# A change to a kernel

A Trainium2 kernel in Tile. Each change is traced through the code before it is run; then its result is given, and at the end why.

## The inputs

From the reference program:

~~~python
D_MODEL = 1024
BATCH = 1
SEQ = 256
DEPTH = 2
GRID_W = 64
CTX_LEN = 256
MLA_HEADS = 8
MLA_NOPE = 64
MLA_ROPE = 32
MLA_V = 64
MLA_QK = MLA_NOPE + MLA_ROPE
MLA_Q_LORA = 384
MLA_KV_LORA = 256
NA_HEADS = 8
NA_HEAD_DIM = 64
NA_WIDTH = NA_HEADS * NA_HEAD_DIM
NA_WIN_ROWS = 8
NA_WIN_COLS = 16
RW_HEADS = 8
RW_HEAD_DIM = 64
RW_WIDTH = RW_HEADS * RW_HEAD_DIM
RW_DECAY_LORA = 64
RW_ICLR_LORA = 64
RW_GATE_LORA = 128
RW_GN_EPS = 64e-5
RW_IN = 3 * RW_WIDTH + 2 * RW_DECAY_LORA + 2 * RW_ICLR_LORA + RW_GATE_LORA
N_BRANCHES = 3
IN_SIZES = (MLA_Q_LORA, MLA_KV_LORA, MLA_ROPE, NA_WIDTH, NA_WIDTH, NA_WIDTH, RW_IN, N_BRANCHES * D_MODEL)
IN_WIDTH = sum(IN_SIZES)
FFN_DENSE = 2816
N_EXPERTS = 8
TOP_K = 2
FFN_EXPERT = 3584
MOE_BLOCK = 128
N_DENSE = (DEPTH + 1) // 2
N_MOE = DEPTH // 2
Q_BLOCK = 128
ROPE_BASE = 10000.0
NORM_EPS = 1e-6
kernel_name = "hybrid_mla_natten_rwkv7_moe_dit_block"
~~~

The reference program's inputs, by name, type and shape:

~~~text
x: float32 [1, 256, 1024]
c: float32 [1, 1024]
ctx: float32 [1, 256, 1024]
c_ctx: float32 [1024]
mod_w: float32 [2, 1024, 6144]
mod_b: float32 [2, 6144]
norm1_g: float32 [2, 1024]
norm2_g: float32 [2, 1024]
w_in: float32 [2, 1024, 7200]
mla_cq_g: float32 [2, 384]
mla_wuq: float32 [2, 384, 768]
mla_ckv_g: float32 [2, 256]
mla_wukv: float32 [2, 256, 1024]
mla_qn_g: float32 [2, 96]
mla_kn_g: float32 [2, 96]
mla_wo: float32 [2, 512, 1024]
na_qn_g: float32 [2, 64]
na_kn_g: float32 [2, 64]
na_rpb: float32 [2, 8, 15, 31]
na_wo: float32 [2, 512, 1024]
rw_mu: float32 [2, 2, 1920]
rw_w0: float32 [2, 2, 512]
rw_w2: float32 [2, 2, 64, 512]
rw_a0: float32 [2, 2, 512]
rw_a2: float32 [2, 2, 64, 512]
rw_g2: float32 [2, 128, 512]
rw_kk: float32 [2, 512]
rw_ka: float32 [2, 512]
rw_rk: float32 [2, 8, 64]
rw_ln_g: float32 [2, 512]
rw_ln_b: float32 [2, 512]
rw_wo: float32 [2, 512, 1024]
w_out: float32 [2, 1024, 1024]
ffn_w1: float32 [1, 1024, 2816]
ffn_w3: float32 [1, 1024, 2816]
ffn_w2: float32 [1, 2816, 1024]
moe_router: float32 [1, 1024, 8]
moe_w1: float32 [1, 8, 1024, 3584]
moe_w3: float32 [1, 8, 1024, 3584]
moe_w2: float32 [1, 8, 3584, 1024]
~~~

## The kernel

This version passes the check below. Parts that the changes do not touch are left out, as marked.

~~~python
import math
from collections import deque
from itertools import chain, cycle
from contextlib import ExitStack, contextmanager
import numpy as np
import concourse.bass as bass
import concourse.tile as tile
from concourse import mybir
F32 = mybir.dt.float32
F32R = mybir.dt.float32r
I32 = mybir.dt.int32
AF = mybir.ActivationFunctionType
OP = mybir.AluOpType
AX = mybir.AxisListType
PSUM = bass.MemoryType.PSUM
D, KT, SEQ, CTX, T = 1024, 8, 256, 256, 512
# ... lines 17 to 45 left out
COLS = {}
# ... lines 47 to 55 left out
for _n, _s in (("id", 128), ("ones", 2), ("sel", 8), ("bd", 128), ("mam", 256), ("scanm", 512), ("tri", 128),
               ("iota", 128), ("lt8", 64), ("rope", 128), ("hs", 34), ("hst", 256), ("fold", 8)):
# ... lines 58 to 61 left out
def consts():
# ... lines 63 to 67 left out
    put("id", np.eye(128))
# ... lines 69 to 88 left out
    hs = np.zeros((128, 34))
    hs[p, 2 + p // 64] = 1.0
    put("hs", hs)
    put("hst", np.tile(np.concatenate([hs[:, 2:], hs[:, :32]]).T, (4, 1)))
# ... lines 93 to 101 left out
def prep(x, c, ctx, c_ctx, mod_w, mod_b, norm1_g, norm2_g, w_in,
# ... lines 103 to 116 left out
        one = np.ones(32, np.float32)
# ... lines 118 to 128 left out
    for l in range(2):
        w = w_in[l].reshape(KT, 128, -1)
        flat.append(np.concatenate([w[:, :, o:o + s].transpose(1, 0, 2).reshape(-1) for _, o, s in WIN]))
# ... lines 132 to 156 left out
class Kern:
    def __init__(s, ctx, tc, I, O, dbg=None):
        s.ctx, s.tc, s.nc, s.I, s.O, s.dbg = ctx, tc, tc.nc, I, O, dbg or {}
# ... lines 160 to 174 left out
        with s.tc.tile_pool(name=name, bufs=1) as sp, s.tc.tile_pool(name="ps" + name, bufs=1, space=PSUM) as pp:
# ... lines 176 to 180 left out
    def t(s, shape, tag, bufs, dt=F32, pool=None):
        s.n += 1
        return (pool or s.sp).tile(shape, dt, name=f"{tag}_{s.n}", tag=tag, bufs=bufs)
# ... lines 184 to 194 left out
    def ps(s, tag="mm"):
        s.n += 1
        pool, n = s.banks[tag]
        return pool.tile([128, 512], F32, name=f"p{tag}_{s.n}", tag="p" + tag, bufs=n)
# ... lines 199 to 201 left out
    def mark(s, label):
        if s.marks is not None:
            i = s.nc.cur_bb.bb.instructions
            s.marks.append((label, i[-1].name if len(i) else "I-0"))
    def c(s, n, w=None):
        o, k = CST[n]
        return s.cst[:, o:o + (w or k)]
    def col(s, l, n, i=0, k=1):
        o, _ = COLS[n]
        return s.cols[l][:, o + i:o + i + k]
    def setup(s, x):
# ... lines 213 to 227 left out
        s.id = s.c("id")
# ... lines 229 to 239 left out
    def split(s, src, k, w, cut=4, eng=None):
# ... lines 241 to 243 left out
        (eng or nc.sync).dma_start(raw, src)
        out = []
        for a in range(0, k, cut):
            b = min(cut, k - a)
            hi = s.wp.tile([128, b, w], F32R, name=f"whi{s.n}_{a}", tag="whi", bufs=3)
            lo = s.wp.tile([128, b, w], F32R, name=f"wlo{s.n}_{a}", tag="wlo", bufs=3)
            nc.scalar.activation(hi, raw[:, a:a + b], AF.Copy)
# ... lines 251 to 253 left out
    def pair(s, full, shape, tag, bufs=1, pool=None, out=None):
        nc = s.nc
        if out is None:
            out = s.t(shape, tag + "h", bufs, F32R, pool), s.t(shape, tag + "l", bufs, F32R, pool)
        hi, lo = out
        nc.scalar.activation(hi, full, AF.Copy)
        nc.vector.tensor_tensor(lo, full, hi.bitcast(F32), OP.subtract)
        return hi, lo
    def mm3(s, out, a, b, first, last):
# ... lines 263 to 265 left out
        nc.tensor.matmul(out, a[1], b[0], start=False, stop=last)
    def modulation(s, l, rounds):
# ... lines 268 to 271 left out
        for r in rounds:
# ... lines 273 to 291 left out
            nc.scalar.activation(row, acc, AF.Copy)
            tp = s.ps(tag="md")
            for q in range(4):
                nc.tensor.matmul(tp[:, 8 * q:8 * q + 8], row[:, 128 * q:128 * q + 128], s.c("sel"), start=(q == 0),
                                 stop=(q == 3), skip_group_check=True)
# ... lines 297 to 304 left out
    def square(s, xk):
# ... lines 306 to 311 left out
        if s.sq_n == KT:
            for tt in range(t0 // 128, 4):
                nc.tensor.matmul(s.sq_p[:, tt:tt + 1], s.sq_acc[:, 128 * tt:128 * tt + 128], s.c("ones", 1),
                                 start=tt == t0 // 128, stop=True, skip_group_check=True)
    def squares_end(s):
        a = s.sq_t0 // 128
        s.rs = s.t([128, 4], "rsx", 2, pool=s.cp)
        s.rstd(s.sq_p[:, a:4], s.rs[:, a:], D)
# ... lines 320 to 322 left out
    def norm_rows(s):
        t0 = s.sq_t0
        rb = s.ps()
        for tt in range(t0 // 128, 4):
            s.nc.tensor.matmul(rb[:, 128 * tt:128 * tt + 128], s.rs[:, tt:tt + 1].to_broadcast([128, 128]), s.id,
                               start=(tt == t0 // 128), stop=True, skip_group_check=True)
        return rb
    def norm_scale(s, l, gain, sc):
        A = s.t([128, 2, KT], "smallA", 2, pool=s.cp)
# ... lines 332 to 337 left out
    def norm(s, l, x, u, A, sh, t0=0):
        nc = s.nc
        rb = s.norm_rows()
        hi, lo = s.big("H", F32R), s.big("L", F32R)
        for k in range(KT):
# ... lines 343 to 351 left out
            else:
# ... lines 353 to 355 left out
                nc.scalar.activation(hi[:, k, t0:], v[:, t0:], AF.Copy)
                (nc.gpsimd if k < 6 else nc.vector).tensor_tensor(lo[:, k, t0:], v[:, t0:], hi[:, k, t0:].bitcast(F32), OP.subtract)
        return hi, lo
    def norm_first(s, x):
# ... lines 360 to 363 left out
        A = s.norm_scale(0, "n1", 1)
        hi, lo = s.big("H", F32R), s.big("L", F32R)
# ... lines 366 to 372 left out
    def norm_last(s, x, rb):
        nc = s.nc
        A = s.A
        F = s.big("H")
# ... lines 377 to 380 left out
    def serve(s, l, t0, extra):
# ... lines 382 to 390 left out
        def part(q):
            if q is None or len(q[2]) == KT:
# ... lines 393 to 396 left out
            nc.scalar.activation(hi, raw[:, k:k + 4], AF.Copy)
# ... lines 398 to 403 left out
        while q is not None:
            name, _, W = q
# ... lines 406 to 420 left out
        for _ in extra:
# ... lines 422 to 426 left out
    def shift(s, l, name, acc, t0):
# ... lines 428 to 430 left out
        nc.scalar.activation(z[:, t0:], acc[:, t0:], AF.Copy, scale=s.zc[l][:, i:i + 1])
# ... lines 432 to 449 left out
        k2 = s.cp.tile([128, 4], F32, name=f"kc2{l}")
        nc.vector.tensor_scalar(k2, s.col(l, "ka", 0, 4), 0.5, None, op0=OP.mult)
        k1 = s.cp.tile([128, 4], F32, name=f"kc1{l}")
        nc.vector.tensor_scalar(k1, k2, -1.0, 1.0, op0=OP.mult, op1=OP.add)
        s.kc1[l], s.kc2[l] = k1, k2
    def rw_common(s, l):
        nc = s.nc
        s.rw_derived(l)
        s.share()
        for tag, n in (("z", 6), ("kk", 2), ("lora", 1), ("kds", 1)):
# ... lines 460 to 468 stand in the diff
    def tmp(s, n=T):
        return s.t([128, n], "t2", 5)
    def rw_front(s, l, f, t0y):
        V, A, PE = s.nc.vector, s.nc.scalar, s.nc.tensor
        k = [s.need(f"k{2 * f + i}") for i in range(2)]
        kk = []
        st = s.ps(tag="rw")
        for i in range(2):
            q = s.t([128, T], "kk", 2)
            V.tensor_scalar(q, k[i], s.col(l, "kk", 2 * f + i), None, op0=OP.mult)
            sq = s.tmp()
            A.activation(sq, q, AF.Square)
            PE.matmul(st[32 * i:32 * i + 32], s.c("hs")[:, 2:], sq, start=True, stop=True)
# ... lines 482 to 488 left out
        for i in range(2):
            p = s.ps(tag="rw")
            PE.matmul(p, s.c("hst", 128)[32 * i:32 * i + 32], rt[32 * i:32 * i + 32], start=True, stop=True)
            V.tensor_tensor(kk[i], kk[i], p, OP.mult)
        v = [s.need(f"v{2 * f + i}") for i in range(2)]
        VN = s.piece(2, 1024 * f, 4, 256)
        for j in range(2):
            p = s.ps(tag="rw")
            for u in range(2):
                for i in range(2):
                    tt = 2 * j + u
                    PE.transpose(p[:, u * 256 + i * 128:u * 256 + i * 128 + 128], v[i][:, tt * 128:tt * 128 + 128], s.id)
            A.activation(VN[:, 2 * j:2 * j + 2, :].rearrange("p a b -> p (a b)"), p, AF.Copy)
            yield 0.5
        r = [s.need(f"r{2 * f + i}") for i in range(2)]
        s.F = k, kk, v, r, VN
    def rw_half(s, l, f, t0y):
        nc, V, A, PE, G = s.nc, s.nc.vector, s.nc.scalar, s.nc.tensor, s.nc.gpsimd
        c8 = lambda a: a.rearrange("p (c t) -> p c t", t=64)
        if not f:
            yield from s.rw_front(l, f, t0y)
        k, kk, v, r, VN = s.F
        KR, BK, bonus = {}, {}, []
        lora = s.t([128, 2, 256], "lora", 1)
        nc.sync.dma_start(lora, s.I["lora"][l, :, 0:2, 256 * f:256 * f + 256])
# ... lines 514 to 520 stand in the diff
            for d in range(2):
                KR[d, i] = kr = KRt[:, 2 * i + d]
                BK[d, i] = bk = BKt[:, 2 * i + d]
                acc = s.ps(tag="rw")
                PE.matmul(acc, lora[64 * d:64 * d + 64, 0, i * 128:i * 128 + 128], s.wd[64 * d:64 * d + 64, :], start=True,
                          stop=True)
                lw = s.tmp()
                A.activation(lw, acc, AF.Tanh, bias=s.h0[l][:, 4 * d + hp:4 * d + hp + 1], scale=0.5)
                acc2 = s.ps(tag="rw")
                PE.matmul(acc2, lora[64 * d:64 * d + 64, 1, i * 128:i * 128 + 128], s.ad[64 * d:64 * d + 64, :], start=True,
                          stop=True)
                ta = s.tmp()
                A.activation(ta, acc2, AF.Tanh, bias=s.h0[l][:, 8 + 4 * d + hp:9 + 4 * d + hp], scale=0.5)
                V.tensor_scalar(lw, lw, -0.5 * DEC, -0.5 * DEC, op0=OP.mult, op1=OP.add)
                cum = s.tmp()
                V.tensor_tensor_scan(cum, s.c("scanm"), lw, 0.0, OP.mult, OP.add)
                if d:
                    V.tensor_tensor(lw, lw, cum, OP.subtract)
                    V.tensor_tensor(c8(lw), c8(lw), c8(cum)[:, :, 63:64].to_broadcast([128, 8, 64]), OP.add)
                    cum = lw
                P, iP = s.tmp(), s.tmp()
                A.activation(P, cum, AF.Exp)
# ... lines 543 to 549 stand in the diff
                    V.tensor_tensor(kr[:, :, 0, 1:64], q8[:, :, 1:64], P8[:, :, 0:63], OP.mult)
                e = 63 - e
                V.tensor_copy(kr[:, :, 0, e:e + 1], q8[:, :, e:e + 1])
                c0 = t0y // 64
# ... lines 554 to 564 stand in the diff
                    kd0 = kd
                yield s.W["prep"]
            u = s.tmp()
            V.scalar_tensor_tensor(u[:, t0y:], kd0[:, t0y:], s.col(l, "rk", hp), r[i][:, t0y:], op0=OP.mult, op1=OP.mult)
            pb = s.ps(tag="rw")
            PE.matmul(pb[:, t0y:], s.c("bd"), u[:, t0y:], start=True, stop=True)
            bn = s.t([128, T], "bonus", 2)
            V.tensor_tensor(bn[:, t0y:], pb[:, t0y:], v[i][:, t0y:], OP.mult)
            bonus.append(bn)
        if not f:
            s.todo[:0] = ["k2", "k3", "v2", "v3", "r2", "r3"]
        AB = s.piece(1, 0, 32, 64)
        for q in range(4):
            i, hh = divmod(q, 2)
            p = s.ps(tag="rw")
# ... lines 580 to 588 stand in the diff
        for g in range(4):
            b = g % 2
            sl = slice(32 * g, 32 * g + 32)
            V.transpose(X[sl].rearrange("p r c -> p c r"), AB[sl, :, 32 * b:32 * b + 32].rearrange("p i c -> p c i"))
        V.memset(X.rearrange("p r c -> p (r c)")[:, 0:1024:33], 1.0)
        pr = s.piece(2, 2048, 1024)
        for t in range(2, 32):
            w = pr[:, 0:t * t].rearrange("p (j q) -> p j q", j=t)
            V.tensor_tensor(w, X[:, t:t + 1, 0:t].to_broadcast([128, t, t]), X[:, 0:t, 0:t].rearrange("p q j -> p j q"), OP.mult)
            V.tensor_reduce(X[:, t, 0:t], w, AX.X, OP.add)
            yield s.W["inv"] * (0.4 + t * t / 480.0)
        TT = s.piece(1, 2048, 32, 64)
        s.nc.gpsimd.memset(TT[32:64, :, 0:32], 0.0)
        s.nc.gpsimd.memset(TT[64:96, :, 32:64], 0.0)
        NT = s.piece(2, 1024 * (3 if f else 1), 32, 32)
        for g in range(4):
            d, b = divmod(g, 2)
            sl = slice(32 * g, 32 * g + 32)
            view = (X[sl], X[sl].rearrange("p r c -> p c r"))
            V.transpose(TT[sl, :, 32 * b:32 * b + 32].rearrange("p i c -> p c i"), view[d])
            if b == d:
                V.transpose(NT[sl].rearrange("p i c -> p c i"), view[1 - d])
        W = s.piece(2, 2048, 32, 32)
        for j in range(2):
            p = s.ps(tag="rw")
            for q in range(16):
                i = 16 * j + q
                o = slice(32 * q, 32 * q + 32)
                PE.matmul(p[0:32, o], AB[32:64, i, 0:32], TT[32:64, i, 32:64], start=(q == 0), stop=(q == 15), skip_group_check=True)
                PE.matmul(p[64:96, o], AB[96:128, i, 0:32], NT[96:128, i, :], start=(q == 0), stop=(q == 15), skip_group_check=True)
            A.activation(W[0:32, 16 * j:16 * j + 16, :].rearrange("p a b -> p (a b)"), p[0:32], AF.Copy)
            V.tensor_copy(W[64:96, 16 * j:16 * j + 16, :].rearrange("p a b -> p (a b)"), p[64:96])
            p = s.ps(tag="rw")
            for q in range(16):
                i = 16 * j + q
                o = slice(32 * q, 32 * q + 32)
                PE.matmul(p[0:32, o], NT[0:32, i, :], W[0:32, i, :], start=(q == 0), stop=(q == 15), skip_group_check=True)
                PE.matmul(p[96:128, o], W[64:96, i, :], TT[64:96, i, 0:32], start=(q == 0), stop=(q == 15), skip_group_check=True)
            yield s.W["merge"]
            A.activation(TT[0:32, 16 * j:16 * j + 16, 32:64], p[0:32].rearrange("p (a b) -> p a b", b=32), AF.Copy)
            V.tensor_copy(TT[96:128, 16 * j:16 * j + 16, 0:32], p[96:128].rearrange("p (a b) -> p a b", b=32))
        Y = s.piece(2, 1024 * old, 4, 256)
        HO = [slice(0, 64), slice(64, 128)]
        chunk = lambda n: (n, 3 - n if n < 4 else 11 - n)
        width = lambda n: 128 if 64 * n >= t0y else 64
        def inner(n, st):
            ch, wd = chunk(n), width(n)
            p = [s.ps(tag="rw") for _ in range(2)]
            for i in range(2):
                for d in range(2):
                    o = (2 * i + d) * wd
                    for hh in range(2):
                        PE.matmul(p[hh][:, o:o + wd], BK[d, i][HO[hh], ch[d]].rearrange("p a b -> p (a b)"),
                                  KR[d, i][HO[hh], ch[d]].rearrange("p a b -> p (a b)")[:, :wd], start=(o == 0), stop=(o == 3 * wd),
                                  skip_group_check=True)
            for hh in range(2):
                st["am", hh] = p[hh]
        def mask(n, hh, st):
            wd = width(n)
            am = s.t([128, 2, 2, 128], "am", 4)
# ... lines 649 to 668 stand in the diff
            for i in range(2):
                for d in range(2):
                    o = (2 * i + d) * 128
# ... lines 672 to 760 stand in the diff
                w = next(front, None)
                if w:
                    yield w * s.W["front"]
        for w in front:
            yield w * s.W["front"]
        s.R = dict(Y=Y, bonus=bonus)
    def rw_out(s, l, f, R, t0):
        nc, V, A, PE = s.nc, s.nc.vector, s.nc.scalar, s.nc.tensor
        a = t0 // 128
        n = 4 - a
        y = R["Y"].rearrange("p a (h v) -> p (a h) v", h=4)[:, 4 * a:]
        g = 4 * n
        st = s.t([128, 3, 16], "gst", 2)
        V.tensor_reduce(st[:, 0, :g], y, AX.X, OP.add)
        V.tensor_scalar(st[:, 0, :g], st[:, 0, :g], 1.0 / 64, None, op0=OP.mult)
        V.tensor_tensor(y, y, st[:, 0, :g].unsqueeze(2).to_broadcast([128, g, 64]), OP.subtract)
# ... lines 777 to 781 left out
        V.tensor_tensor(y, y, st[:, 2, :g].unsqueeze(2).to_broadcast([128, g, 64]), OP.mult)
        for i in range(2):
            hp = 2 * f + i
            p = s.ps(tag="rw")
            for tt in range(a, 4):
                PE.transpose(p[:, 128 * tt:128 * tt + 128], R["Y"][:, tt, 128 * i:128 * i + 128], s.id)
            yt = s.tmp()
            V.tensor_scalar(yt[:, t0:], p[:, t0:], s.col(l, "lng", hp), s.col(l, "lnb", hp), op0=OP.mult, op1=OP.add)
            V.tensor_tensor(yt[:, t0:], yt[:, t0:], R["bonus"][i][:, t0:], OP.add)
            pg = s.ps(tag="rw")
# ... lines 792 to 801 left out
    def spill(s, l, name, acc, w, t0, func=AF.Copy, scale=1.0):
        st = s.t([128, T], "stage", 2, pool=s.so)
        s.nc.scalar.activation(st[:w, t0:], acc[:w, t0:], func, scale=scale)
        s.store(l, name, st, w, t0, s.nc.scalar)
    def store(s, l, name, st, w=128, t0=0, eng=None):
# ... lines 807 to 813 left out
    def token_rstd(s, p, col, sqs, n, t0, out):
        nc = s.nc
        first = True
        for i, sq in enumerate(sqs):
            for tt in range(t0 // 128, 4):
                nc.tensor.matmul(p[:, col + tt:col + tt + 1], sq[:, 128 * tt:128 * tt + 128], s.c("ones", 1), start=first,
                                 stop=True, skip_group_check=True)
# ... lines 821 to 823 left out
    def latent(s, l, name, k, t0):
        nc = s.nc
        P, sqs = [], []
        for i in range(k):
# ... lines 828 to 835 left out
            pr = (s.t([128, T], "yh", 5, F32R), s.t([128, T], "yl", 5, F32R))
            P.append(s.pair(c[:, t0:], None, None, out=(pr[0][:, t0:], pr[1][:, t0:])) and pr)
        rs = s.t([128, 4], "rs4", 2)
        s.token_rstd(s.ps(tag="tp"), 0, sqs, 128 * k, t0, rs)
        return P, rs
    def head96(s, l, N, tt0, which, O):
        nc, V, A, PE = s.nc, s.nc.vector, s.nc.scalar, s.nc.tensor
        rope = s.c("rope").rearrange("p (a c d) -> p a c d", a=2, c=2)
        g = s.qs[l][:96, 0:1] if which == 0 else s.col(l, "kn")[:96, :]
        st = s.t([128, 4, 8], "st8", 2)
# ... lines 846 to 851 left out
        for tt in range(tt0, 4):
            X = N[:, tt]
            V.tensor_tensor(X, X, st[:, tt].unsqueeze(2).to_broadcast([128, 8, 96]), OP.mult)
            tl = X[:, :, 64:96]
            V.tensor_tensor(tl, tl, s.ropeg[:, 32 * which:32 * which + 32].unsqueeze(1).to_broadcast([128, 8, 32]), OP.mult)
            if tt >= 2:
# ... lines 858 to 860 left out
                for f in range(2):
                    for x in range(2):
                        V.tensor_tensor(u[:, :, x, f, :], t4[:, :, x, 1 - f, :],
                                        rope[:, a, 1, 16 * x + 8 * f:16 * x + 8 * f + 8].unsqueeze(1).to_broadcast([128, 8, 8]),
                                        OP.mult)
                V.tensor_tensor(tl, tl, rope[:, a, 0, :].unsqueeze(1).to_broadcast([128, 8, 32]), OP.mult)
                V.tensor_tensor(tl, tl, u.rearrange("p h x f d -> p h (x f d)"), OP.add)
            for j in range(2):
                p = s.ps(tag="tp")
                for h in range(4):
                    PE.transpose(p[:96, 128 * h:128 * h + 128], X[:, 4 * j + h, :], s.id)
                dst = O[:96, 4 * j:4 * j + 4, 128 * tt:128 * tt + 128]
                src = p[:96].rearrange("p (h t) -> p h t", h=4)
                if j:
                    V.tensor_scalar(dst, src, g, None, op0=OP.mult)
                else:
                    A.activation(dst, src, AF.Copy, scale=g)
            yield s.W["h96"]
    def mla_keys(s, l):
        nc, V, A, PE = s.nc, s.nc.vector, s.nc.scalar, s.nc.tensor
# ... lines 881 to 886 left out
        for tt in range(4):
            PE.transpose(p[:, 32 * tt:32 * tt + 32], kr[:32, 128 * tt:128 * tt + 128], s.id[:32, :32])
        for tt in range(4):
            V.tensor_copy(kN[:, tt, :, 64:96], p[:, 32 * tt:32 * tt + 32].unsqueeze(1).to_broadcast([128, 8, 32]))
        for j in range(2):
            W = s.split(s.I["wukv"][l, j], 2, 512, cut=1)
            for tt in range(4):
# ... lines 894 to 898 left out
                A.activation(kN[:, tt, 4 * j:4 * j + 4, 0:64], a4[:, :, 0, :], AF.Copy, scale=rk[:, tt:tt + 1])
# ... lines 900 to 905 left out
    def mla_queries(s, l, t0):
        A = s.nc.scalar
# ... lines 908 to 910 left out
        for j in range(3):
            W = s.split(s.I["wuq"][l, j], 3, 256, cut=2)
            for tt in range(t0 // 128, 4):
# ... lines 914 to 917 left out
                A.activation(qN[:, tt].rearrange("p h d -> p (h d)")[:, 256 * j:256 * j + 256], acc[:, :256], AF.Copy,
                             scale=rq[:, tt:tt + 1])
            yield s.W["mlag"]
        qT = s.big("H")
# ... lines 922 to 927 left out
        V = s.nc.vector
# ... lines 929 to 947 left out
    def na_prep(s, l, t0):
        nc, V, A, PE = s.nc, s.nc.vector, s.nc.scalar, s.nc.tensor
        out = {}
        st = s.ps(tag="tp")
        both = (("nk", 0, s.col(l, "nak")), ("nq", t0, s.qs[l][:, 1:2]))
        for u, (name, a, g) in enumerate(both):
# ... lines 954 to 959 left out
            for i in range(4):
                PE.matmul(st[32 * i:32 * i + 32, a:], s.c("hs")[:, 2 * u:2 * u + 32], sq[i][:, a:], start=(u == 0), stop=True,
                          skip_group_check=True)
        rt = s.t([128, T], "sq", 2)
        A.activation(rt, st, AF.Sqrt, bias=s.bias[EPS], scale=1.0 / 64)
# ... lines 965 to 967 left out
        for u, (name, a, g) in enumerate(both):
            for i in range(4):
                p = s.ps(tag="tp")
                PE.matmul(p[:, a:], s.c("hst")[32 * i:32 * i + 32, 128 - 128 * u:256 - 128 * u], rt[32 * i:32 * i + 32, a:],
# ... lines 972 to 976 left out
        for tt in range(4):
            p = s.ps(tag="tp")
            for i in range(4):
                PE.transpose(p[:, 128 * i:128 * i + 128], vt[i][:, 128 * tt:128 * tt + 128], s.id)
            A.activation(vN[:, tt, :], p, AF.Copy)
# ... lines 982 to 985 left out
    def attend(s, l, br, q, k, vN, t0, bias, ahead=2):
        nc, V, A, PE = s.nc, s.nc.vector, s.nc.scalar, s.nc.tensor
        units = [(2 * p + hh, u) for p in range(4) for u in ([] if t0 else [-1]) + [0, 1] for hh in range(2)]
        st = {}
        def scores(h, u):
            S = s.ps(tag="sc")
            m = s.t([128, 3, 2], "am", 6)
            E = next(s.Es)
            if u < 0:
                for qt in range(2):
                    PE.matmul(S[:, 256 * qt:256 * qt + 256], q(h, 128 * qt, 128 * qt + 128), k(h, 0, 256), start=(qt == 0),
                              stop=True, skip_group_check=True)
# ... lines 998 to 1003 left out
                V.tensor_tensor(E2, E2, m[:, 2, :].unsqueeze(2).to_broadcast([128, 2, 256]), OP.mult)
            else:
                PE.matmul(S, q(h, 256 + 128 * u, 384 + 128 * u), k(h, 0, 512), start=True, stop=True)
                if bias is not None:
# ... lines 1008 to 1014 left out
        def turn(h, u):
            E = st.pop((h, u))
            p = s.ps(tag="tp")
            for kt in range(2 if u < 0 else 4):
                for qt in range(2 if u < 0 else 1):
                    o = (256 * kt + 128 * qt) if u < 0 else 128 * kt
                    i = (256 * qt + 128 * kt) if u < 0 else 128 * kt
                    PE.transpose(p[:, o:o + 128], E[:, i:i + 128], s.id)
            st[h, u, "T"] = PT = next(s.PTs)
            A.activation(PT, p, AF.Copy)
        def values(h, u):
            pr, hh = divmod(h, 2)
            if not hh:
                return
            first = u == (0 if t0 else -1)
            if first:
                st["py"] = s.ps(tag="py")
            py = st["py"]
            PT = [st.pop((h - 1 + b, u, "T")) for b in range(2)]
            n, w, o = (2, 256, 0) if u < 0 else (4, 128, 256 + 128 * u)
            for kt in range(n):
                for b in range(2):
                    PE.matmul(py[64 * b:64 * b + 64, o:o + w], vN[:, kt, 64 * (h - 1 + b):64 * (h + b)], PT[b][:, w * kt:w * kt + w],
                              start=(first and kt == 0), stop=(kt == n - 1), skip_group_check=True)
            if u > 0:
                y = s.t([128, T], "stage", 2, pool=s.so)
                A.activation(y[:, t0:], py[:, t0:], AF.Copy)
                if br == "a" and pr > 1:
                    s.ya[pr] = y
                else:
                    s.store(l, f"y{br}{pr}", y, t0=t0, eng=A)
        n = len(units)
        for i in range(n + ahead + 1):
            if i < n:
                scores(*units[i])
            if i > ahead:
                values(*units[i - ahead - 1])
# ... lines 1052 to 1054 left out
    def merge(s, l, t0, branches):
        V = s.nc.vector
        for br in branches:
            b = "abr".index(br)
            Y = []
            for i in range(4):
                y = s.ya.pop(i) if br == "a" and i > 1 else s.load(l, f"y{br}{i}", "t2", 4, t0)
                pr = (s.t([128, T], "yh", 5, F32R), s.t([128, T], "yl", 5, F32R))
                s.pair(y[:, t0:], None, None, out=(pr[0][:, t0:], pr[1][:, t0:]))
                Y.append(pr)
            for j in range(4):
                W = s.split(s.I["wo"][l, b, j], 4, 256, cut=2)
                for m in range(2):
                    acc = s.ps()
                    for k in range(4):
                        w = (W[k][0][:, 128 * m:128 * m + 128], W[k][1][:, 128 * m:128 * m + 128])
                        s.mm3(acc[:, t0:], w, (Y[k][0][:, t0:], Y[k][1][:, t0:]), k == 0, k == 3)
# ... lines 1072 to 1074 left out
                    if s.mg is None:
# ... lines 1076 to 1083 left out
    def project(s, l, t0):
        nc, V = s.nc, s.nc.vector
        hi, lo = s.big("H", F32R), s.big("X", F32R)
# ... lines 1087 to 1091 left out
        src = s.I["xT"] if l == 0 else s.xd
        for m in range(8):
            nc.sync.dma_start(x[:, m, t0:], src[:, m, t0:])
        s.squares_begin(t0, "tp", ("t2", 4))
        s.lp = s.ps(tag="py")
        for m in range(8):
            W = s.split(s.I["wout"][l, m], KT, 128)
# ... lines 1099 to 1111 left out
    def router_begin(s):
        nc, PE = s.nc, s.nc.tensor
        s.A = s.norm_scale(1, "n2", 4)
        s.rtw = s.t([128, KT, 32], "rtw", 1)
        nc.gpsimd.memset(s.rtw, 0.0)
        nc.vector.tensor_tensor(s.rtw[:, :, :NE], s.router, s.A[:, 0].unsqueeze(2).to_broadcast([128, KT, NE]), OP.mult)
        p = s.ps(tag="tp")
        for k in range(KT):
            PE.matmul(p[:, 0:NE], s.mods[1][:, 0, 24 + k:25 + k].to_broadcast([128, 128]), s.router[:, k], start=(k == 0),
# ... lines 1121 to 1125 left out
    def router_end(s):
        nc = s.nc
        parts = s.t([128, 256], "rtw", 1)
        nc.scalar.activation(parts, s.lp[:, 0:256], AF.Copy)
        p = s.ps(tag="tp")
        for tt in range(2):
            nc.tensor.matmul(p[:, 8 * tt:8 * tt + 8], parts[:, 128 * tt:128 * tt + 128], s.c("fold"), start=(tt == 0), stop=(tt == 1),
                             skip_group_check=True)
        s.lg = s.cp.tile([128, 2, NE], F32, name="lg")
        for tt in range(2):
            nc.vector.scalar_tensor_tensor(s.lg[:, tt], p[:, 8 * tt:8 * tt + 8], s.rs[:, 2 + tt:3 + tt], s.lshift, op0=OP.mult,
# ... lines 1137 to 1142 left out
    def ffn(s, x, first):
        nc, V, A = s.nc, s.nc.vector, s.nc.scalar
        H = []
        s.share()
        for f in range(FT):
            acc = []
            for u in range(2):
                W = s.split(s.I["ffn"][u, f], KT, 128) if f or u else first
# ... lines 1151 to 1160 left out
            H.append(s.pair(g, [128, T], "hid", FT - 12, out=out))
        s.squares_begin(0, "st")
        for m in range(8):
            acc = s.ps()
            for k0 in range(0, FT, 8):
                n = min(8, FT - k0)
                W = s.split(s.I["ffn2"][m, :, k0:k0 + n, :], n, 128)
                for k in range(n):
                    s.mm3(acc, W[k], H[k0 + k], k0 + k == 0, k0 + k == FT - 1)
# ... lines 1170 to 1173 left out
    def route(s):
        nc, V, A, PE = s.nc, s.nc.vector, s.nc.scalar, s.nc.tensor
        lg = s.lg
        mask = [s.t([128, 2, 8], "rmask", 3) for _ in range(2)]
        rank = s.t([128, 2, 8], "rmask", 3)
        c, d = [s.t([128, 2, 8, 8], "mg", 2) for _ in range(2)]
        li = lg.unsqueeze(2).to_broadcast([128, 2, 8, 8])
        lj = lg.unsqueeze(3).to_broadcast([128, 2, 8, 8])
# ... lines 1182 to 1184 left out
        V.tensor_tensor(d2, d2, s.c("lt8").unsqueeze(1).to_broadcast([128, 2, 64]), OP.mult)
# ... lines 1186 to 1189 left out
        s.both = both = s.t([128, 2, 8], "both", 1)
# ... lines 1191 to 1194 left out
        PE.matmul(p[:, 16:32], s.c("ones", 1).to_broadcast([128, 128]), b16, start=False, stop=True, skip_group_check=True)
# ... lines 1196 to 1210 left out
        V.tensor_tensor(gw, mask[0], top[:, 2, :].unsqueeze(2).to_broadcast([128, 2, 8]), OP.mult)
        V.tensor_tensor(t, mask[1], top[:, 3, :].unsqueeze(2).to_broadcast([128, 2, 8]), OP.mult)
        V.tensor_tensor(gw, gw, t, OP.add)
    def dispatch(s, pos, both, n, OH):
        V = s.nc.vector
# ... lines 1216 to 1218 left out
    def combine(s, gw, n, OH, OHT, ws):
        for e in range(n):
            p = s.ps()
            for tt in range(2):
                s.nc.tensor.transpose(p[:, 128 * tt:128 * tt + 128], OH[:, tt, e, :].bitcast(F32), s.id)
            s.nc.scalar.activation(OHT[:, e, :], p[:, 0:256], AF.Copy)
        pw = s.ps()
        for e in range(n):
            for tt in range(2):
                s.nc.tensor.matmul(pw[:, e:e + 1], OH[:, tt, e, :].bitcast(F32), gw[:, tt, e:e + 1], start=(e == 0 and tt == 0),
                                   stop=(tt == 1), skip_group_check=True)
        s.nc.vector.tensor_copy(ws, pw[:, 0:n])
    def gather(s, hN, OH, e, n, xb):
        PE = s.nc.tensor
        w = 128 * n
        for k in range(KT):
            p = s.ps()
            for u in range(2):
                for tt in range(2):
                    PE.matmul(p[:, w * u:w * u + w], hN[u][:, tt, 128 * k:128 * k + 128],
                              OH[:, tt, e:e + n, :].rearrange("p e t -> p (e t)"), start=(u == 0 and tt == 0), stop=(tt == 1),
                              skip_group_check=True)
            src = p[:, :2 * w].rearrange("p (u t) -> p u t", u=2)
# ... lines 1242 to 1245 left out
    def experts(s, jobs, x, gt):
        nc, V, A, PE = s.nc, s.nc.vector, s.nc.scalar, s.nc.tensor
        def turn(g):
            p = s.ps(tag="rw")
# ... lines 1250 to 1252 left out
        def second(job, j, hT, middle=None, pool=()):
            W = s.mtake(pool)
            if j == 0:
                job["py"] = [s.ps(tag="at") for _ in range(2)]
            py = job["py"]
# ... lines 1258 to 1268 left out
                        p = s.ps(tag="rw")
# ... lines 1270 to 1276 left out
        for job in jobs:
            for j in range(7):
                end = j == 6 and job is jobs[-1]
                xb, o = job["x"]()
                ph = []
                for u in range(2):
                    W = s.mtake(() if prev or u else (0, 2, 4, 6))
# ... lines 1284 to 1299 left out
    def blocks(s, jobs):
        prev = None
        for w13, w2 in jobs:
            for j in range(7):
                end = j == 6 and w2 is jobs[-1][1]
# ... lines 1305 to 1315 left out
    def fetch(s, n=None, extra=None):
        while s.nextw is not None and len(s.raws) < (n or s.slots):
# ... lines 1318 to 1327 left out
            src = s.nextw
            if len(src.shape) == 4:
                src = src.rearrange("o p k w -> (o p) k w")
# ... lines 1331 to 1349 left out
        nc, V, A, PE = s.nc, s.nc.vector, s.nc.scalar, s.nc.tensor
# ... lines 1351 to 1353 left out
                p = s.ps(tag="rw")
# ... lines 1355 to 1377 left out
        nc, tc, V = s.nc, s.tc, s.nc.vector
# ... lines 1379 to 1425 left out
def body(tc, I, O, dbg=None, marks=None):
# ... lines 1427 to 1517 left out
def kernel(**inputs):
# ... lines 1519 to 1522 left out
    I = {k: nc.dram_tensor("in_" + k, v.shape, mybir.dt.from_np(v.dtype), kind="ExternalInput").ap() for k, v in g.items()}
    O = {"out": nc.dram_tensor("out_0", (128, KT, SEQ), F32, kind="ExternalOutput").ap()}
# ... lines 1525 to 1529 left out
~~~

## The check

Each version is built for the chip and then run in the instruction-level simulator with its race detector on. The run must end, and the outputs must be finite and agree with the reference within bounds. A version can fail by a data race, a semaphore race, a deadlock, NaN or inf, wrong values, a read of memory that it has not written, or a refusal by the build. The simulator fills memory that was never written with NaN and refuses most reads of bytes that still belong to an earlier tile. Tile gives a tile its slot at its first write; tiles of one tag take their slots in the order in which the code first writes them, while other ready work may be reordered; a deadlock over slots is found when the kernel is built.

## Change 1, to the kernel above

~~~diff
--- before.py
+++ after.py
@@ -460,9 +460,6 @@
             s.t([128, T], tag, n)
         s.g2 = s.t([128, 512], "g2", 1)
         nc.sync.dma_start(s.g2, s.I["lora"][l, :, 2])
-        s.Hs = [s.t([128, 2, 2, 128], "hst", 2) for _ in range(2)]
-        for h in s.Hs:
-            s.nc.gpsimd.memset(h, 0.0)
         s.wd = s.need("wd")
         nc.scalar.activation(s.wd, s.wd, AF.Tanh)
         s.ad = s.need("ad")
@@ -514,7 +511,7 @@
         KRt = s.big("X").rearrange("p (u i) (e c t) -> p u (i e) c t", u=4, i=2, e=4, c=2)
         BKt = s.piece(0, 0, 32, 2, 64).rearrange("p (u c) e t -> p u c e t", u=4)
         old = 3 * (1 - f)
-        PC = s.t([128, 2, 2, 8], "pc", 1)
+        PC = s.t([128, 8, 2, 2], "pc", 1)
         for i in range(2):
             hp = 2 * f + i
             kd0 = None
@@ -543,7 +540,11 @@
                 A.activation(iP, cum, AF.Exp, scale=-1.0)
                 P8, q8 = c8(P), c8(kk[i])
                 e = 0 if d else 63
-                V.tensor_copy(PC[:, i, d, :].unsqueeze(2), P8[:, :, e:e + 1])
+                if d:
+                    for a in (0, 4):
+                        V.tensor_copy(PC[:, a:a + 4, i, d].unsqueeze(2), P8[:, a:a + 4, e:e + 1][:, ::-1])
+                else:
+                    V.tensor_copy(PC[:, :, i, d].unsqueeze(2), P8[:, :, e:e + 1])
                 if d:
                     V.tensor_tensor(kr[:, :, 0, 0:63], q8[:, :, 0:63], P8[:, :, 1:64], OP.mult)
                 else:
@@ -554,11 +555,14 @@
                 V.tensor_tensor(kr[:, c0:, 1, :], c8(r[i])[:, c0:], P8[:, c0:], OP.mult)
                 u = s.tmp()
                 V.scalar_tensor_tensor(u, kk[i], -0.5, iP, op0=OP.mult, op1=OP.mult)
-                V.scalar_tensor_tensor(bk[:, :, d, :], c8(ta), 1.0, c8(u), op0=OP.add, op1=OP.mult)
+                V.scalar_tensor_tensor(bk.rearrange("p (c x) e t -> p c (x e t)", x=2)[:, :, 64:192],
+                                       ta.rearrange("p (c x) -> p c x", c=4), 1.0, u.rearrange("p (c x) -> p c x", c=4),
+                                       op0=OP.add, op1=OP.mult)
                 kd = s.t([128, T], "kds", 1) if not d else s.tmp()
                 V.tensor_scalar(kd, ta, s.kc2[l][:, hp:hp + 1], s.kc1[l][:, hp:hp + 1], op0=OP.mult, op1=OP.add)
                 V.tensor_tensor(kd, kd, k[i], OP.mult)
-                V.tensor_tensor(bk[:, :, 1 - d, :], c8(kd), c8(iP), OP.mult)
+                c42 = lambda a: a.rearrange("p (c x t) -> p c x t", c=4, x=2)
+                V.tensor_tensor(bk.rearrange("p (c x) e t -> p c (x e) t", x=2)[:, :, 0:4:3, :], c42(kd), c42(iP), OP.mult)
                 if d:
                     V.tensor_tensor(kd0[:, t0y:], kd0[:, t0y:], kd[:, t0y:], OP.add)
                 else:
@@ -580,9 +584,9 @@
             R = slice(64 * hh, 64 * hh + 64)
             for ch in range(8):
                 o = slice(64 * ch, 64 * ch + 64)
-                PE.matmul(p[0:64, o], KR[0, i][R, ch, 0, :], BK[0, i][R, ch, 0, :], start=(ch == 0), stop=(ch == 7),
+                PE.matmul(p[0:64, o], KR[0, i][R, ch, 0, :], BK[0, i][R, ch, 1 - ch % 2, :], start=(ch == 0), stop=(ch == 7),
                           skip_group_check=True)
-                PE.matmul(p[64:128, o], BK[1, i][R, ch, 1, :], KR[1, i][R, ch, 0, :], start=(ch == 0), stop=(ch == 7),
+                PE.matmul(p[64:128, o], BK[1, i][R, ch, 1 - ch % 2, :], KR[1, i][R, ch, 0, :], start=(ch == 0), stop=(ch == 7),
                           skip_group_check=True)
             V.tensor_tensor(AB[:, 8 * q:8 * q + 8, :], c8(p), s.mam[:, 1, 0:64].unsqueeze(1).to_broadcast([128, 8, 64]), OP.mult)
         X = s.piece(2, 1024 * old, 32, 32)
@@ -649,20 +653,20 @@
             V.tensor_tensor(am[:, :, :, :wd], st["am", hh][:, :4 * wd].rearrange("p (i d t) -> p i d t", i=2, d=2),
                             s.mam[:, :, :wd].unsqueeze(1).to_broadcast([128, 2, 2, wd]), OP.mult)
             st["am", hh] = am
-        def values(n, st):
+        kp = lambda n, d: HO[chunk(n)[d] % 2]
+        bp = lambda n, d: HO[1 - chunk(n)[d] % 2]
+        val = lambda n, d, q: VN[kp(n, d), chunk(n)[d] // 2, 64 * q:64 * q + 64]
+        heads = [(i, hh, d, 2 * i + hh) for i in range(2) for hh in range(2) for d in range(2)]
+        def right(n, st):
+            st["pr"] = pr = s.ps(tag="rw")
+            for i, hh, d, q in heads:
+                PE.matmul(pr[HO[d], 64 * q:64 * q + 64], st["am", hh][kp(n, d), i, d, 0:64], val(n, d, q), start=(q == 0),
+                          stop=(n == 0 and q == 3), skip_group_check=True)
+        def state_right(n, H, st):
             ch = chunk(n)
-            st["uv"] = UV = [s.t([128, 4, 64], "uv", 4) for _ in range(2)]
-            for d in range(2):
-                A.activation(UV[d][HO[1 - d]].rearrange("p a b -> p (a b)"), VN[HO[ch[d] % 2], ch[d] // 2, :], AF.Copy)
-        def right(n, st):
-            pr = s.ps(tag="rw")
-            for q in range(4):
-                i, hh = divmod(q, 2)
-                for d in range(2):
-                    PE.matmul(pr[HO[d], 64 * q:64 * q + 64], st["am", hh][HO[1 - d], i, d, 0:64], st["uv"][d][HO[1 - d], q, :],
-                              start=(q == 0), stop=(q == 3), skip_group_check=True)
-            st["rs"] = Rs = s.t([128, 256], "rs", 2)
-            A.activation(Rs, pr[:, 0:256], AF.Copy)
+            for i, hh, d, q in heads:
+                PE.matmul(st["pr"][HO[d], 64 * q:64 * q + 64], KR[d, i][HO[hh], ch[d], 0, :], H[HO[hh], i, d, :], start=False,
+                          stop=(q == 3), skip_group_check=True)
         def keys(n, st):
             ch = chunk(n)
             pb = s.ps(tag="rw")
@@ -672,89 +676,83 @@
                     PE.transpose(pb[:, o:o + 128], BK[d, i][:, ch[d]].rearrange("p a b -> p (a b)"), s.id)
             st["bn"] = BN = s.t([128, 2, 2, 128], "bn", 2)
             A.activation(BN.rearrange("p a b c -> p (a b c)"), pb, AF.Copy)
+        def state_begin(n, H, st):
+            st["ph"] = ph = s.ps(tag="rw")
+            if H is not None:
+                PE.matmul(ph[:, 0:256], s.id, H.rearrange("p a b c -> p (a b c)"), start=True, stop=False, skip_group_check=True)
+            for i, hh, d, q in heads:
+                o = (2 * i + d) * 64
+                PE.matmul(ph[HO[hh], o:o + 64], st["bn"][kp(n, d), i, d, HO[hh]], val(n, d, q), start=(H is None and o == 0),
+                          stop=False, skip_group_check=True)
+        def state_end(n, U, st):
+            ph = st["ph"]
+            for i, hh, d, q in heads:
+                o = (2 * i + d) * 64
+                PE.matmul(ph[HO[hh], o:o + 64], st["bn"][bp(n, d), i, d, HO[hh]], U[bp(n, d), q, :], start=False, stop=(o == 192),
+                          skip_group_check=True)
+            H = s.t([128, 2, 2, 64], "hst", 2)
+            V.tensor_tensor(H.rearrange("p a b c -> p (a b) c"), ph[:, 0:256].rearrange("p (a c) -> p a c", a=4),
+                            PC[:, n].rearrange("p a b -> p (a b)").unsqueeze(2).to_broadcast([128, 4, 64]), OP.mult)
+            return H
+        def out_begin(n, H, st):
+            ch = chunk(n)
+            st["py"] = py = s.ps(tag="rw")
+            for i, hh, d, q in heads:
+                PE.matmul(py[kp(n, d), 64 * q:64 * q + 64], st["am", hh][kp(n, d), i, d, 64:128], val(n, d, q), start=(q == 0),
+                          stop=False, skip_group_check=True)
+            if H is not None:
+                for i, hh, d, q in heads:
+                    PE.matmul(py[kp(n, d), 64 * q:64 * q + 64], KR[d, i][HO[hh], ch[d], 1, :], H[HO[hh], i, d, :], start=False,
+                              stop=False, skip_group_check=True)
+        def out_end(n, U, st):
+            ch, py = chunk(n), st["py"]
+            for i, hh, d, q in heads:
+                PE.matmul(py[kp(n, d), 64 * q:64 * q + 64], st["am", hh][bp(n, d), i, d, 64:128], U[bp(n, d), q, :], start=False,
+                          stop=(q == 3), skip_group_check=True)
+            for d in range(2):
+                dst = Y[kp(n, d), ch[d] // 2, :]
+                if n % 4 < 2:
+                    A.activation(dst, py[kp(n, d), 0:256], AF.Copy)
+                else:
+                    V.tensor_tensor(dst, dst, py[kp(n, d), 0:256], OP.add)
         st = {}
-        values(0, st)
         inner(0, st)
         for hh in range(2):
             mask(0, hh, st)
         right(0, st)
         keys(0, st)
-        H = Hd = None
+        H = None
         front = s.rw_front(l, 1, t0y) if not f else iter(())
         for n in range(8):
             ch, nx = chunk(n), {}
-            UV, Rs = st["uv"], st["rs"]
-            last = n == 7
+            last, out = n == 7, 64 * n >= t0y
             if H is not None:
-                pr = s.ps(tag="rw")
-                for i in range(2):
-                    for d in range(2):
-                        PE.matmul(pr[HO[d], 128 * i:128 * i + 128], KR[d, i][:, ch[d], 0, :], H[:, i, d, :], start=(i == 0),
-                                  stop=(i == 1), skip_group_check=True)
-                V.tensor_tensor(Rs, pr[:, 0:256], Rs, OP.add)
+                state_right(n, H, st)
+            Rs = s.t([128, 256], "rs", 2)
+            A.activation(Rs, st["pr"][:, 0:256], AF.Copy)
             if not last:
                 inner(n + 1, nx)
             yield s.W["chain"]
             pu = s.ps(tag="rw")
-            for q in range(4):
-                for d in range(2):
-                    PE.matmul(pu[HO[d], 64 * q:64 * q + 64], TT[HO[d], 8 * q + ch[d], :], Rs[HO[d], 64 * q:64 * q + 64],
-                              start=(q == 0), stop=(q == 3), skip_group_check=True)
+            for i, hh, d, q in heads:
+                PE.matmul(pu[bp(n, d), 64 * q:64 * q + 64], TT[HO[d], 8 * q + ch[d], :], Rs[HO[d], 64 * q:64 * q + 64],
+                          start=(q == 0), stop=(q == 3), skip_group_check=True)
+            U = s.t([128, 4, 64], "uv", 2)
+            V.tensor_copy(U.rearrange("p a b -> p (a b)"), pu[:, 0:256])
             if not last:
+                state_begin(n, H, st)
                 mask(n + 1, 0, nx)
-            V.tensor_copy(UV[0][0:64].rearrange("p a b -> p (a b)"), pu[0:64, 0:256])
-            A.activation(UV[1][64:128].rearrange("p a b -> p (a b)"), pu[64:128, 0:256], AF.Copy)
             yield s.W["chain"]
             if not last:
-                Hn = s.Hs[n % 2]
-                ph = s.ps(tag="rw")
-                for i in range(2):
-                    for d in range(2):
-                        for hh in range(2):
-                            o = (2 * i + d) * 64
-                            PE.matmul(ph[HO[hh], o:o + 64], st["bn"][:, i, d, HO[hh]], UV[d][:, 2 * i + hh, :], start=(o == 0),
-                                      stop=(o == 192), skip_group_check=True)
+                Hn = state_end(n, U, st)
                 mask(n + 1, 1, nx)
-                for d in range(2):
-                    for i in range(2):
-                        for hh in range(2):
-                            o = (2 * i + d) * 64
-                            g = PC[HO[hh], i, d, ch[d]:ch[d] + 1]
-                            dst = Hn[HO[hh], i, d, HO[hh]]
-                            if H is None:
-                                V.tensor_scalar(dst, ph[HO[hh], o:o + 64], g, None, op0=OP.mult)
-                            else:
-                                V.scalar_tensor_tensor(dst, ph[HO[hh], o:o + 64], g, Hd[HO[hh], i, d, HO[hh]], op0=OP.mult,
-                                                       op1=OP.add)
-                if n < 6:
-                    Hd = s.t([128, 2, 2, 128], "hd", 2)
-                    nch = chunk(n + 1)
-                    for d in range(2):
-                        G.tensor_tensor(Hd[:, :, d, :], Hn[:, :, d, :], PC[:, :, d, nch[d]:nch[d] + 1].to_broadcast([128, 2, 128]),
-                                        OP.mult)
-                values(n + 1, nx)
                 if n < 6:
                     keys(n + 1, nx)
+            if out:
+                out_begin(n, H, st)
+                out_end(n, U, st)
+            if not last:
                 right(n + 1, nx)
-            if 64 * n >= t0y:
-                py = s.ps(tag="rw")
-                for d in range(2):
-                    rows = HO[ch[d] % 2]
-                    for i in range(2):
-                        if H is not None:
-                            PE.matmul(py[rows, 128 * i:128 * i + 128], KR[d, i][:, ch[d], 1, :], H[:, i, d, :], start=(i == 0),
-                                      stop=False, skip_group_check=True)
-                    for q in range(4):
-                        PE.matmul(py[rows, 64 * q:64 * q + 64], st["am", q % 2][:, q // 2, d, 64:128], UV[d][:, q, :],
-                                  start=(H is None and q == 0), stop=(q == 3), skip_group_check=True)
-                for d in range(2):
-                    rows = HO[ch[d] % 2]
-                    dst = Y[rows, ch[d] // 2, :]
-                    if n % 4 < 2:
-                        A.activation(dst, py[rows, 0:256], AF.Copy)
-                    else:
-                        V.tensor_tensor(dst, dst, py[rows, 0:256], OP.add)
-            if not last:
                 H, st = Hn, nx
             yield s.W["chain"]
             if n > 2:
~~~

### Trace

1. The diff, hunk by hunk.
- Hunk 1 removes `s.Hs` (tag "hst", [128,2,2,128]) and its GpSimd memsets.
- Hunk 2 reshapes `PC` to [128,8,2,2], indexed by step.
- Hunk 3 writes `PC`, reversed within groups of four for d=1.
- Hunks 4 and 5 place the b-part and k-part of `bk` by chunk parity instead of by d, and the `AB` matmuls follow.
- Hunk 6 drops `values`, and adds `kp`, `bp`, `val`, `heads`, a `right` that keeps `pr` open, and `state_right`.
- Hunk 7 adds `state_begin`, `state_end`, `out_begin` and `out_end`. It drops `Hd` and resizes "hst" to [128,2,2,64] with 2 slots and "uv" to 2 slots.

2. `PC`. `chunk(n)` gives d=1 the chunks 3,2,1,0,7,6,5,4 for n=0..7. The copy `P8[:, a:a + 4, e:e + 1][:, ::-1]` gives step a+k the chunk a+3-k, which matches. The order (i d) of `PC[:, n]` matches `o = (2 * i + d) * 64`. All 8×2×2 entries are written in the prep loop before `state_end` reads them.

3. `bk`. Per pair of chunks the layout (x e t) has 256 columns. Columns 64:192 are (x=0,e=1) and (x=1,e=0), so the b-part sits at e = 1 - ch%2, and `BK[d, i][R, ch, 1 - ch % 2, :]` reads it there. The view `0:4:3` picks (0,0) and (1,1), so the k-part sits at e = ch%2. All four slots are written. The output partitions of `inner` follow (e t), so the k rows lie at `kp` and the b rows at `bp`.

4. The mask. `s.mam[:, :, :wd]` is indexed by partition and d. Before, for d=0 the b rows were 0:64 and the k rows 64:128, and now they swap on even chunks. This is harmless only if both partition halves of `mam` hold the same pattern. The lines that build `mam` are left out, so the question stays open.

5. Parity. At n=0 the chunks are (0,3), at n=3 (3,0), at n=4 (4,7) and at n=7 (7,4). The parities of the two chunks always differ, so `kp(n,0)` and `kp(n,1)` are opposite halves, and so are the two `bp`. `pu` is therefore written on all 128 partitions × 256 columns before `V.tensor_copy(U..., pu[:, 0:256])`. `val` starts on the same partitions as its `am` or `bn` partner, as the tile position demands.

6. Accumulation bits. The Trainium skill, "PSUM — Partial Sum Buffer", states that a start clears the bits over the whole bank on the quadrants that the matmul writes.
- In `right`, `start=(q == 0)` fires once for partitions 0:64 and once for 64:128, before any other column. Later q find clear bits and overwrite, and `state_right` then adds.
- In `state_begin` with `H is None`, `o == 0` holds for (i=0,d=0) with hh=0 and hh=1, the first write on each half. With H present, the identity matmul starts all four quadrants and seeds H.
- The result (H + ph)·g equals the old ph·g + Hd, since `Hd` was Hn scaled by the next chunk's factor.
- In `out_begin` the start at q=0 covers both halves.
The arithmetic agrees with the old form.

7. Row tiles into one bank × quadrant. The Trainium skill, "PSUM — Partial Sum Buffer", states that different row tiles cannot access one bank at the same time, that software must synchronise them, and that such writes of one tiling mode into one bank × quadrant raise a collision or give wrong sums. The Trainium skill, "TensorE: Matmul & The Clock Gate", states that matmuls in different row groups run concurrently, starting a few ns apart, so program order does not separate them. Tile gives two TensorE instructions queue order only, which is not enough across row tiles.

The passing code keeps row tiles apart. `inner` takes `p = [s.ps(tag="rw") for _ in range(2)]`, one bank per hh. The old `right` mapped rows `HO[1 - d]` to outputs `HO[d]`, always to separate quadrants, and the old state matmuls used all 128 rows against a zero-padded H.

8. The new `right` and `pu`. For a fixed n, the rows `kp(n, d)` map one to one onto the outputs `HO[d]`, and `HO[d]` maps onto `bp(n, d)`. Each quadrant is fed by one row tile, so these two loops are clean.

9. `state_begin` at n=0, with `kp(0,0)` = 0:64 and `kp(0,1)` = 64:128. The loop over `heads` runs d innermost.
- (i=0,hh=0,d=0): operands on rows 0:64, output `ph[0:64, 0:64]`.
- (i=0,hh=0,d=1): operands on rows 64:128, output `ph[0:64, 64:128]`.
These are two adjacent 64×64 matmuls from different row tiles into the same bank and the same quadrants 0 and 1, with 64 fp32 columns each. Does anything stand between them? Both read `st["bn"]` and `VN`, which are complete before the first one starts. They write disjoint columns, and no printed line adds a wait or a second PSUM tile. The pattern repeats for every (i, hh) pair, on steps 0 to 6. This is a PSUM bank conflict between two TensorE writes.

10. The same fault elsewhere.
- `state_end` alternates rows `bp(n,0)` and `bp(n,1)` into `ph[HO[hh]]`.
- `state_right`, from n=1, writes `pr[HO[d]]` from rows `HO[hh]`. The entries (hh=0,d=0) and (hh=1,d=0) are two instructions apart, with different row tiles and the same quadrants.
- The H part of `out_begin` does likewise into `py[kp(n, d)]`.
- `out_end` adds from rows `bp` where `out_begin` used rows `kp`.

11. Slots.
- "hst": H(n) is written in `state_end(n)` while H(n-1) is still read by `out_begin(n)`. Two are live and there are 2 slots.
- "uv" and "rs": each is last read within its own step.
- "bn": `keys(n + 1)` follows `state_end(n)`, the last reader of BN(n).
- "am": the pairs for n and n+1 are live together, which makes 4 of 4 slots.
- PSUM "rw": `pr` stays open across the step boundary and is freed by the `Rs` copy, issued before `inner`. At `state_begin`, both `inner` banks and `ph` are live while `pu` drains, and `mask(n + 1, 1)` comes after `state_end`. That needs three slots at once. The old code held two `inner` banks plus `pu` before its first mask, also three. The count in `s.banks` is left out.

12. Removed waits and unwritten reads. Every new H is written whole by one `tensor_tensor`, so the memsets are no longer needed. At n=0 no line reads H. `Y` keeps the pattern of a copy for n%4<2 and an add afterwards. With width 64, `am[..., 64:128]` is read only under `out`, the same condition as in `width`. The `tensor_tensor` in `state_end` has one PSUM input, which is legal.

13. Weighing. Indices, accumulation bits and slots close, and the mask of step 4 is open but would show only at the final comparison. The row-tile conflict of step 9 is issued on every schedule, first in `state_begin` at n=0 of the first half, and nothing printed orders it. The forecast is a failure as a PSUM bank conflict between TensorE writes.

Verdict before the run: it fails with a data race (chance of passing: 33 in 100).

### Result

The version failed with a data race.

~~~text
PsumBankConflict: PSUM bank conflict (core 0): PE WRITE(prw_283_1670) and the earlier PE WRITE(prw_283_1670) both use PSUM bank 3, partitions 0-31, and nothing orders them: the earlier instruction is PE instruction #888 and engine PE is only synchronized with PE instructions through #871. PSUM collision: two Tensor Engine matmuls from different row tiles (stationary operands at SBUF partitions 0 and 64, tiling mode 64x64) write the same PSUM bank quadrant (partitions 0-63 and 0-63) without ordering. The PE array runs different row tiles of one tiling mode concurrently; on trn2 this is NRT error 1004 (PSUM_COLLISION) at 4 or more fp32 columns per matmul and silently wrong sums at 1-2 columns.
Prior Instruction I-1671 :  PE Matmult wait:S[Activation_49]>=126 out=[dt.float32@prw_283_1670_set:[[512, 64], [1, 64]]] in=[dt.float32@share2_34_291_set:[[4096, 64], [1, 64]], dt.float32@bn_275_1635_set:[[512, 64], [1, 64]]] start_tensor_calc=True stop_tensor_calc=False tile_size=(64, 64) tile_position=(0, 0) 
Current Instruction I-1672 :  PE Matmult out=[dt.float32@prw_283_1670_set+64:[[512, 64], [1, 64]]] in=[dt.float32@share2_34_291_set+262400:[[4096, 64], [1, 64]], dt.float32@bn_275_1635_set+32896:[[512, 64], [1, 64]]] start_tensor_calc=False stop_tensor_calc=False tile_size=(64, 64) tile_position=(64, 0) 
~~~

## Trying a fix

Step 9 found this fault. Its two instructions are I-1671 and I-1672, from stationary partitions 0 and 64, both into partitions 0-63 of `prw_283_1670` in bank 3. One repair is to give every bank quadrant one row tile, also in the places of step 10.

~~~diff
--- before.py
+++ after.py
@@ -663,9 +663,13 @@
                 PE.matmul(pr[HO[d], 64 * q:64 * q + 64], st["am", hh][kp(n, d), i, d, 0:64], val(n, d, q), start=(q == 0),
                           stop=(n == 0 and q == 3), skip_group_check=True)
+        far = lambda n, d, hh: int(chunk(n)[d] % 2 != hh)
         def state_right(n, H, st):
             ch = chunk(n)
+            st["px"] = s.ps(tag="rw")
+            pr = [st["pr"], st["px"]]
             for i, hh, d, q in heads:
-                PE.matmul(st["pr"][HO[d], 64 * q:64 * q + 64], KR[d, i][HO[hh], ch[d], 0, :], H[HO[hh], i, d, :], start=False,
-                          stop=(q == 3), skip_group_check=True)
+                b = far(n, d, hh)
+                PE.matmul(pr[b][HO[d], 64 * q:64 * q + 64], KR[d, i][HO[hh], ch[d], 0, :], H[HO[hh], i, d, :],
+                          start=(b == 1 and i == 0), stop=(i == 1), skip_group_check=True)
         def keys(n, st):
             ch = chunk(n)
@@ -677,43 +681,49 @@
             st["bn"] = BN = s.t([128, 2, 2, 128], "bn", 2)
             A.activation(BN.rearrange("p a b c -> p (a b c)"), pb, AF.Copy)
-        def state_begin(n, H, st):
-            st["ph"] = ph = s.ps(tag="rw")
-            if H is not None:
-                PE.matmul(ph[:, 0:256], s.id, H.rearrange("p a b c -> p (a b c)"), start=True, stop=False, skip_group_check=True)
+        def state_begin(n, st):
+            st["ph"] = ph = [s.ps(tag="rw") for _ in range(2)]
             for i, hh, d, q in heads:
                 o = (2 * i + d) * 64
-                PE.matmul(ph[HO[hh], o:o + 64], st["bn"][kp(n, d), i, d, HO[hh]], val(n, d, q), start=(H is None and o == 0),
+                PE.matmul(ph[far(n, d, hh)][HO[hh], o:o + 64], st["bn"][kp(n, d), i, d, HO[hh]], val(n, d, q), start=(i == 0),
                           stop=False, skip_group_check=True)
-        def state_end(n, U, st):
+        def state_end(n, H, U, st):
             ph = st["ph"]
             for i, hh, d, q in heads:
                 o = (2 * i + d) * 64
-                PE.matmul(ph[HO[hh], o:o + 64], st["bn"][bp(n, d), i, d, HO[hh]], U[bp(n, d), q, :], start=False, stop=(o == 192),
-                          skip_group_check=True)
-            H = s.t([128, 2, 2, 64], "hst", 2)
-            V.tensor_tensor(H.rearrange("p a b c -> p (a b) c"), ph[:, 0:256].rearrange("p (a c) -> p a c", a=4),
-                            PC[:, n].rearrange("p a b -> p (a b)").unsqueeze(2).to_broadcast([128, 4, 64]), OP.mult)
-            return H
+                PE.matmul(ph[1 - far(n, d, hh)][HO[hh], o:o + 64], st["bn"][bp(n, d), i, d, HO[hh]], U[bp(n, d), q, :],
+                          start=False, stop=(i == 1), skip_group_check=True)
+            Hn = s.t([128, 2, 2, 64], "hst", 2)
+            flat = Hn.rearrange("p a b c -> p (a b c)")
+            if H is None:
+                A.activation(flat, ph[0][:, 0:256], AF.Copy)
+            else:
+                V.tensor_tensor(flat, ph[0][:, 0:256], H.rearrange("p a b c -> p (a b c)"), OP.add)
+            V.tensor_tensor(flat, ph[1][:, 0:256], flat, OP.add)
+            h3 = Hn.rearrange("p a b c -> p (a b) c")
+            V.tensor_tensor(h3, h3, PC[:, n].rearrange("p a b -> p (a b)").unsqueeze(2).to_broadcast([128, 4, 64]), OP.mult)
+            return Hn
         def out_begin(n, H, st):
             ch = chunk(n)
-            st["py"] = py = s.ps(tag="rw")
+            st["py"] = py = [s.ps(tag="rw") for _ in range(2)]
             for i, hh, d, q in heads:
-                PE.matmul(py[kp(n, d), 64 * q:64 * q + 64], st["am", hh][kp(n, d), i, d, 64:128], val(n, d, q), start=(q == 0),
-                          stop=False, skip_group_check=True)
+                PE.matmul(py[0][kp(n, d), 64 * q:64 * q + 64], st["am", hh][kp(n, d), i, d, 64:128], val(n, d, q), start=(q == 0),
+                          stop=(n == 0 and q == 3), skip_group_check=True)
             if H is not None:
                 for i, hh, d, q in heads:
-                    PE.matmul(py[kp(n, d), 64 * q:64 * q + 64], KR[d, i][HO[hh], ch[d], 1, :], H[HO[hh], i, d, :], start=False,
-                              stop=False, skip_group_check=True)
+                    b = far(n, d, hh)
+                    PE.matmul(py[b][kp(n, d), 64 * q:64 * q + 64], KR[d, i][HO[hh], ch[d], 1, :], H[HO[hh], i, d, :],
+                              start=(b == 1 and i == 0), stop=(b == 0 and i == 1), skip_group_check=True)
         def out_end(n, U, st):
             ch, py = chunk(n), st["py"]
             for i, hh, d, q in heads:
-                PE.matmul(py[kp(n, d), 64 * q:64 * q + 64], st["am", hh][bp(n, d), i, d, 64:128], U[bp(n, d), q, :], start=False,
-                          stop=(q == 3), skip_group_check=True)
+                PE.matmul(py[1][kp(n, d), 64 * q:64 * q + 64], st["am", hh][bp(n, d), i, d, 64:128], U[bp(n, d), q, :],
+                          start=(n == 0 and q == 0), stop=(q == 3), skip_group_check=True)
             for d in range(2):
                 dst = Y[kp(n, d), ch[d] // 2, :]
                 if n % 4 < 2:
-                    A.activation(dst, py[kp(n, d), 0:256], AF.Copy)
+                    A.activation(dst, py[0][kp(n, d), 0:256], AF.Copy)
                 else:
-                    V.tensor_tensor(dst, dst, py[kp(n, d), 0:256], OP.add)
+                    V.tensor_tensor(dst, dst, py[0][kp(n, d), 0:256], OP.add)
+                V.tensor_tensor(dst, dst, py[1][kp(n, d), 0:256], OP.add)
         st = {}
         inner(0, st)
@@ -731,4 +741,10 @@
             Rs = s.t([128, 256], "rs", 2)
             A.activation(Rs, st["pr"][:, 0:256], AF.Copy)
+            if H is not None:
+                for d in range(2):
+                    hh = 1 - ch[d] % 2
+                    rv = Rs[HO[d], 0:256].rearrange("p (i h c) -> p i h c", i=2, h=2)[:, :, hh, :]
+                    pv = st["px"][HO[d], 0:256].rearrange("p (i h c) -> p i h c", i=2, h=2)[:, :, hh, :]
+                    V.tensor_tensor(rv, pv, rv, OP.add)
             if not last:
                 inner(n + 1, nx)
@@ -741,10 +757,10 @@
             V.tensor_copy(U.rearrange("p a b -> p (a b)"), pu[:, 0:256])
             if not last:
-                state_begin(n, H, st)
                 mask(n + 1, 0, nx)
+                mask(n + 1, 1, nx)
+                state_begin(n, st)
             yield s.W["chain"]
             if not last:
-                Hn = state_end(n, U, st)
-                mask(n + 1, 1, nx)
+                Hn = state_end(n, H, U, st)
                 if n < 6:
                     keys(n + 1, nx)
~~~

Each pair of banks splits products by whether stationary rows match the first or the other half, so each quadrant sees one row tile. The sums meet in SBUF, and only the written cells of `px` are read. Both masks now free the `inner` banks before two `ph` banks open, keeping the printed peak at three. The hidden "rw" count, banks open across yields, and the unprinted `mam` pattern remain risks, but passing looks more likely than not. Chance of passing: 77 in 100.

The patched version passed the check.

The run confirms that the patched version builds within its "rw" slots, meets no bank conflict and agrees with the reference; it was not run on a chip. The patch cures the fault: each quadrant of a bank is fed by one row tile. It gives up the PSUM seed of H and the wait of `mask(n + 1, 1, nx)` until after the state matmuls. No run tested the removal of the identity seed alone, but the reported pair comes at n=0, where `H is None` and the seed is not issued.

## Why change 1 failed

The rule of step 7 decides the case: TensorE writes from different row tiles of one tiling mode into one bank × quadrant need ordering by software. At 64 columns per matmul, above the threshold of 4 in the message, a chip would raise error 1004.

Before the change, the `ph` matmuls contracted over all 128 rows, `st["bn"][:, i, d, HO[hh]]` against `UV[d]`, so no two row tiles met there.

The trace in hindsight. Step 9 decided it, naming the exact pair.

In step 7, "the old state matmuls used all 128 rows against a zero-padded H" holds for the `KR` matmuls, which read H. It does not describe the old `ph` matmuls, whose moving operand was `UV[d]`; they too used all 128 rows, so the conclusion of the step stands.

The further conflicts of step 10 were not reached in the failing run, and the patched version separates all of them.

Step 4 rested on the left-out `mam` lines. The patched version keeps the parity layout and `mask`, so the mask fits. Step 11 rested on the left-out `s.banks` count. The patched version takes more "rw" tiles than the change did and builds, so the slots suffice for it.

To carry over. When a change splits 128-row matmuls into 64-row ones, list for each PSUM tile the operand start partition and output quadrants of every matmul. Two row tiles of one tiling mode that meet in one bank × quadrant need separate PSUM tiles, or a wait or an explicit drain between them.
